# A change to a kernel

A Trainium2 kernel in raw Bass. Each change is traced through the code before it is run; then its result is given, and at the end why.

## The inputs

From the reference program:

~~~python
D_MODEL = 1024
BATCH = 1
SEQ = 1024
DEPTH = 1
DEC_BATCH = 8
DEC_SEQ = 4
PAST_LEN = 8192
PAGE_SIZE = 128
HEAD_DIM = 64
H_A = D_MODEL // 2 // HEAD_DIM
H_B = D_MODEL // 2 // HEAD_DIM
G_B = 2
R_B = H_B // G_B
H_TOTAL = H_A + H_B
D_MIX = H_TOTAL * HEAD_DIM
DILATED_PATTERNS = ((128, 1), (512, 4), (2048, 16))
A_WINDOW = 2048
BAND_BLOCK = 128
NSA_BLOCK = 64
NSA_TOPN = 16
NSA_WINDOW = 512
SEL_QCHUNK = 32
FORCE_SCORE = 1e4
N_BUCKETS = 32
BUCKET_MAX_DIST = 2048
D_FF = 2816
CONV_W = 3
EPS = 1e-6
NEG = -1e30
ATT_SCALE = HEAD_DIM ** -0.5
IN_SPLITS = (H_A * HEAD_DIM, H_A * HEAD_DIM, H_A * HEAD_DIM, H_B * HEAD_DIM) + (G_B * HEAD_DIM,) * 6 + (3 * H_B,)
N_IN = sum(IN_SPLITS)
kernel_name = 'hybrid_dilated_nsa_convffn_step'
~~~

The reference program's inputs, by name, type and shape:

~~~text
x_prompt: float32 [1, 1024, 1024]
x_sample: float32 [8, 4, 1024]
cache_a_k: float32 [1, 8, 2048, 8, 64]
cache_a_v: float32 [1, 8, 2048, 8, 64]
cache_win_k: float32 [1, 8, 512, 2, 64]
cache_win_v: float32 [1, 8, 512, 2, 64]
cache_cmp_k: float32 [1, 640, 128, 2, 64]
cache_cmp_v: float32 [1, 640, 128, 2, 64]
cache_slc_k: float32 [1, 640, 128, 2, 64]
cache_slc_v: float32 [1, 640, 128, 2, 64]
state_conv: float32 [1, 8, 2, 5632]
page_table: int32 [8, 64]
norm_attn: float32 [1, 1024]
w_in: float32 [1, 1024, 2840]
rel_bias: float32 [32, 16]
pe_cmp_k: float32 [1, 64, 64]
w_cmp_k1: float32 [1, 4096, 64]
w_cmp_k2: float32 [1, 64, 64]
pe_cmp_v: float32 [1, 64, 64]
w_cmp_v1: float32 [1, 4096, 64]
w_cmp_v2: float32 [1, 64, 64]
w_out: float32 [1, 1024, 1024]
norm_ffn: float32 [1, 1024]
w_up: float32 [1, 1024, 5632]
conv_w: float32 [1, 3, 5632]
conv_b: float32 [1, 5632]
w_down: float32 [1, 2816, 1024]
norm_final: float32 [1024]
~~~

## The kernel

This version passes the check below. Parts that the changes do not touch are left out, as marked.

~~~python
from contextlib import ExitStack
import numpy as np
import concourse.bass as bass
from concourse import mybir
F32 = mybir.dt.float32
I32 = mybir.dt.int32
ALU = mybir.AluOpType
ACT = mybir.ActivationFunctionType
AXX = mybir.AxisListType.X
P = 128
D = 1024
KC = D // P
SEQ = 1024
NB, NT = 8, 4
RS = NB * NT
ROWS = SEQ + RS
NTILE = SEQ // P + 1
# ... lines 18 to 25 left out
DFF = 2816
NFF = DFF // P
# ... lines 28 to 35 left out
def rows_of(t):
    return P if t < SEQ // P else RS
# ... lines 38 to 41 left out
    def sb(self, name, shape, dt=F32):
        return self.stack.enter_context(self.nc.sbuf_tensor(f"{self.stage}_{name}", shape, dt))
    def ps(self, name, shape):
        return self.stack.enter_context(self.nc.psum_tensor(f"{self.stage}_{name}", shape, F32))
    def sem(self, name):
        handle = self.nc.alloc_semaphore(name=f"{self.stage}_{name}")
        self.sems.append(handle)
        return handle
# ... lines 50 to 56 left out
    NS = 8
# ... lines 58 to 80 left out
def input_projection(nc, io, scr, pre):
# ... lines 82 to 84 left out
    NG = 3
# ... lines 86 to 97 left out
    NX = len(jobs)
# ... lines 99 to 172 left out
        sq = m.sb("sq", [P, 2, D])
        gain = m.sb("gain", [P, D])
# ... lines 175 to 177 left out
        ident = m.sb("ident", [P, P])
# ... lines 179 to 185 left out
        ss = m.sb("ss", [P, NTILE])
        ms = m.sb("ms", [P, NTILE])
        rms2 = m.sb("rms2", [P, NTILE])
        rstd = m.sb("rstd", [P, NTILE])
        ps = m.ps("ps", [P, NP, 512])
        xin = pre.ring[:, :, :, :].rearrange("p a t c -> p (a t c)")[:, 0:NTILE * D].rearrange("p (t n) -> p t n", t=NTILE)
# ... lines 192 to 196 left out
        s_x = [m.sem(f"x_loaded{g}") for g in range(NG)]
# ... lines 198 to 207 left out
        s_sq = m.sem("squares_summed")
        s_ms = m.sem("mean_square")
        s_rstd = m.sem("rstd")
        s_xn = m.sem("x_normed")
# ... lines 212 to 215 left out
        block = m.block()
# ... lines 217 to 436 left out
    (part, n), (step, cols) = x.ap
    cols //= tiles
    return bass.AP(x.tensor, x.offset + step * (cols - 1), [[part, n], [step * cols, tiles], [-step, cols]])
def prompt_attention(nc, io, scr, mixT, wo, cv, s_mix, s_wo, s_cvl):
    QT = SEQ // P
    NKIND = 3
    NIT = NKIND * 4
    U = NIT * QT
# ... lines 445 to 466 left out
        ident = m.sb("ident", [P, P])
# ... lines 468 to 496 left out
        s_tr = m.sem("probs_transposed")
# ... lines 498 to 505 left out
        block = m.block()
# ... lines 507 to 743 left out
def compress(nc, io, scr, pre):
# ... lines 745 to 748 left out
    NS = pre.NS
    NSTEP = (NPASS - 2) * NQ
    with ExitStack() as stack:
        m = Mem(nc, stack, "cmp")
        ident = m.sb("ident", [P, P])
# ... lines 754 to 758 left out
        half = m.sb("half", [P, 2, 512])
# ... lines 760 to 765 left out
        s_z = m.sem("zeroed")
        s_fd = m.sem("fold_ready")
        s_w2 = m.sem("second_weights_loaded")
        s_tr = m.sem("bank_transposed")
# ... lines 770 to 775 left out
        s_g = m.sem("gelu_done")
# ... lines 777 to 779 left out
        block = m.block()
# ... lines 781 to 824 left out
        def _(pe):
            def bank_free(u):
                if u >= 3:
                    wait_copied(pe, u - 3)
# ... lines 829 to 978 left out
def compressed_and_dilated(nc, io, scr, mixB, GB, Qb):
    QT = SEQ // P
# ... lines 981 to 985 left out
    NS = 7
    PER = 16 * (FAR + 2)
    with ExitStack() as stack:
        m = Mem(nc, stack, "cd")
        ident = m.sb("ident", [P, P])
# ... lines 991 to 1046 left out
        s_z = m.sem("zeroed")
# ... lines 1048 to 1081 left out
        block = m.block()
# ... lines 1083 to 1166 left out
        def _(pe):
# ... lines 1168 to 1173 left out
            def bank_free(u):
                if u >= 2:
                    wait_copied(u - 2)
# ... lines 1177 to 1339 left out
        def _(act):
# ... lines 1341 to 1357 left out
            for s in range(NB + 4):
                if s < NB:
                    key_copies(act, copy, d_ca, 0, s, 0)
                for g in range(2):
                    if s == 4 + 4 * g:
                        act.wait_ge(d_nm, g + 1)
                        nc.scalar.activation(PR[:, g, :], psS[:, 0:NK], ACT.Exp, bias=nm[:, g:g + 1], scale=1.0,
                                             accum_out=sm[:, g:g + 1]).then_inc(d_ex, 1)
# ... lines 1366 to 1378 left out
                if s == 1:
                    act.wait_ge(s_v, 6)
                    for t in range(2):
                        r = nc.scalar.activation(Ps[:, t, :], psX[:, 2, t * NBLK:t * NBLK + NBLK], ACT.Exp, bias=nms[:, t:t + 1], scale=1.0,
                                                 accum_out=sms[:, t:t + 1])
# ... lines 1384 to 1401 left out
        def _(dve):
# ... lines 1403 to 1479 left out
            for s in range(NB + 4):
                for g in range(2):
# ... lines 1482 to 1487 left out
                    if s == 7 + 4 * g:
# ... lines 1489 to 1491 left out
                        for h2 in range(2):
                            r = slice(h2 * HD, h2 * HD + HD)
                            at = flat[r, u % 2 * 512 + h2 * NT:u % 2 * 512 + h2 * NT + 1]
# ... lines 1495 to 1546 left out
def sample_selected(nc, io, scr, mixB, GB, Qb, idx):
# ... lines 1548 to 1550 left out
    N = 4 * 512
    LROW = N + NT
    NW = LW + NT
    with ExitStack() as stack:
        m = Mem(nc, stack, "sb")
        ident = m.sb("ident", [P, P])
# ... lines 1557 to 1560 left out
        work = m.sb("work", [P, 2 * LROW + 2 * N])
# ... lines 1562 to 1589 left out
        S = m.sb("S", [NB, 32])
# ... lines 1591 to 1613 left out
        s_tr = m.sem("bank_transposed")
# ... lines 1615 to 1617 left out
        s_z = m.sem("new_logits_cleared")
# ... lines 1619 to 1621 left out
        s_wl = m.sem("window_logits")
# ... lines 1623 to 1640 left out
        block = m.block()
# ... lines 1642 to 1644 left out
        def add(*key):
# ... lines 1646 to 1746 left out
        def _(pe):
            def bank_free(u):
                if u >= 3:
                    wait_copied(pe, u - 3)
            def replicate_bias():
                pe.wait_ge(s_h, 16 * NT)
                for c in range(NQ):
                    for j in range(4):
                        at = hist[:, 16 * c + 4 * j:16 * c + 4 * j + 1]
# ... lines 1756 to 1956 left out
        def _(act):
# ... lines 1958 to 1973 left out
            for b in range(NB + 1):
                for c in range(NQ):
                    if b < NB:
                        key_copies(act, True, copy, b, c)
                    if b == 0 and c == 0:
                        for w in range(2):
                            act.wait_ge(s_wn, 2 * w + 2)
                            nc.scalar.activation(LWn[:, w, :], LWn[:, w, :], ACT.Exp, bias=nmw[:, w:w + 1], scale=1.0,
                                                 accum_out=smw[:, w:w + 1]).then_inc(s_we, 1)
                    if b == 0 and c == 1:
                        window_prob_copies(act, True, copy)
                    if b >= 1 and c == 0:
                        act.wait_ge(s_nm, b)
                        x = L[(b - 1) % 2]
                        nc.scalar.activation(x, x, ACT.Exp, bias=nm[:, b - 1:b], scale=1.0,
                                             accum_out=sm[:, b - 1:b]).then_inc(s_ex, 1)
# ... lines 1990 to 1999 left out
        def _(dve):
# ... lines 2001 to 2079 left out
            dve.reciprocal(rS[:, :], S[:, :]).then_inc(s_rs, 1)
            dve.wait_ge(s_rs, 1)
            dve.tensor_tensor(esum[:, :].rearrange("p (j q) -> p j q", j=4), es[:, :].rearrange("p (j q) -> p j q", j=4),
                              rS[:, :].unsqueeze(1).to_broadcast([NB, 4, 32]), ALU.mult).then_inc(s_f, 1)
            u = use["weights",]
            dve.wait_ge(s_tr, u + 1)
# ... lines 2086 to 2088 left out
            dve.tensor_tensor(stackW[:, :, :], stack4[:, :].unsqueeze(1).to_broadcast([P, NB, 32]),
                              wg[:, :].unsqueeze(2).to_broadcast([P, NB, 32]), ALU.mult).then_inc(s_f, 1)
            dve.wait_ge(s_fp, 2)
            for w in range(2):
                r = dve.tensor_tensor(o1[:, w, :], psS[:, w, 0:NB * 32], GB[:, 1 + w, :], ALU.mult)
            r.then_inc(s_f, 1)
            for w in range(2):
                dve.wait_ge(s_f, 7 + w)
                dve.tensor_tensor(mixB[:, :], mixB[:, :], o1[:, w, :], ALU.add).then_inc(s_f, 1)
def ffn(nc, io, scr, G, mixT, wo, cv, s_mix, s_wo, s_cvl, s_moved):
# ... lines 2099 to 2107 stand in the diff
    down = [0, 1, 2, 3, 4, 5, 8, 6, 7]
# ... lines 2109 to 2147 stand in the diff
        s_x = [m.sem(f"x_loaded{i}") for i in range(3)]
        s_cv = m.sem("conv_transposed")
        s_cc = m.sem("conv_copied")
# ... lines 2151 to 2153 left out
        s_x1 = m.sem("half_added")
        s_sq = m.sem("squares_summed")
        s_ms = m.sem("mean_square")
        s_r2 = m.sem("mean_square_inverted")
        s_rs = m.sem("rstd")
        s_xn = m.sem("x_normed")
        s_tr = m.sem("half_transposed")
        s_ha = m.sem("half_copied_by_act")
# ... lines 2162 to 2170 stand in the diff
        s_cs = m.sem("state_kept")
        s_tc = m.sem("state_transposed")
# ... lines 2173 to 2180 stand in the diff
        s_dc = m.sem("down_parts_copied")
        s_da = m.sem("down_half_added")
        s_dsq = m.sem("down_squares_summed")
        s_dm = m.sem("down_mean_square")
        s_dr2 = m.sem("down_mean_square_inverted")
        s_drs = m.sem("down_rstd")
        s_y = m.sem("y_ready")
        s_st = [m.sem(f"y_stored{i}") for i in range(NX)]
# ... lines 2189 to 2194 stand in the diff
            return scr["x1"][t * P:t * P + rows_of(t), :]
        @block.sync
        def _(sp):
            def store_state(c):
                sp.wait_ge(s_tk, c + 1)
                for v in range(2):
                    for r0, r1, name in ((0, 2, "new_conv_p"), (2, NS, "new_conv_s")):
                        dst = io[name][:, v * DFF + 2 * c * P:v * DFF + 2 * c * P + 2 * P].rearrange("r (j n) -> r j n", j=2)
# ... lines 2203 to 2241 stand in the diff
            for i, t in enumerate(down):
                n = rows_of(t)
                sp.wait_ge(s_y, i + 1)
                dst = io["y_prompt"][t * P:t * P + n, :] if t < T8 else io["y_sample"][:, :]
                sp.dma_start(dst, x2[0:n, i % NX, :]).then_inc(s_st[i % NX], 16)
                if i + NX < NTILE:
                    sp.wait_ge(s_st[i % NX], 16 * (i // NX + 1))
                    t = down[i + NX]
                    sp.dma_start(x2[0:rows_of(t), i % NX, :], x1_rows(t)).then_inc(s_x2[i % NX], 16)
                if i == 4:
                    store_state(NST - 1)
            sp.wait_ge(s_ts, 64 * NST)
            sp.wait_ge(s_moved, 4 * (NB + 1) * 16)
            for i in range(NX):
                sp.wait_ge(s_st[i], 16 * len(range(i, NTILE, NX)))
        @block.tensor
        def _(pe):
            def out_parts():
                for half in range(2):
                    for k in range(KC):
                        o = RS * (k % 4)
# ... lines 2263 to 2266 left out
            def out_sum():
                pe.wait_ge(s_k4, 1)
                for half in range(2):
                    pe.wait_ge(s_sc, half + 1)
                    pe.matmul(ps[0:RS, half, :], stack4[:, :], part[:, half, :], start=True, stop=True).then_inc(s_op, 1)
            def out_tile(i):
                t = order[i]
                for half in range(2):
                    j = 2 * i + half
                    if j >= 6:
                        pe.wait_ge(s_x1, j - 5)
                    for k in range(KC):
                        mm = pe.matmul(ps[:, j % 6, :], mixT[:, k, t * P:t * P + P], wo[:, k, half * 512:half * 512 + 512],
                                       start=(k == 0), stop=(k == KC - 1))
                    mm.then_inc(s_op, 1)
            def transposes(i):
                n = rows_of(order[i])
                pe.wait_ge(s_xn, i + 1)
                pe.wait_ge(s_cc, 2)
                for half in range(2):
                    if i >= 1:
# ... lines 2288 to 2326 stand in the diff
                    for k in range(NFF):
                        mm = pe.matmul(ps[:, bank[i] + half, :], G[:, k, t * P:t * P + P],
                                       wd(k)[:, half * 512:half * 512 + 512], start=(k == 0), stop=(k == NFF - 1))
                    mm.then_inc(s_dp, 1)
            def down_parts():
                for half in range(2):
                    for k in range(NFF):
                        o = RS * (k % 4)
                        mm = pe.matmul(ps[o:o + RS, 2 + half, :], G[:, k, SEQ:ROWS], wd(k)[:, half * 512:half * 512 + 512],
                                       start=(k < 4), stop=(k >= NFF - 4), tile_position=(0, o))
                        if k >= NFF - 4:
                            mm.then_inc(s_dq, 1)
            def down_sum():
                for half in range(2):
                    pe.wait_ge(s_dc, half + 1)
                    pe.matmul(ps[0:RS, 2 + half, :], stack4[:, :], part2[:, half, :], start=True, stop=True).then_inc(s_dp, 1)
# ... lines 2343 to 2347 left out
            for u in range(2 * NFF):
                mm = pe.transpose(ps[:, 6 + u // NFF, (u % NFF) * NCV:(u % NFF) * NCV + NCV], cv[:, u * P:u * P + P],
# ... lines 2350 to 2352 left out
            for i in range(1, NTILE + 2):
                if i < NTILE:
                    out_tile(i)
# ... lines 2356 to 2364 stand in the diff
                for i in range(4):
                    t = down[i]
# ... lines 2367 to 2376 stand in the diff
                            mm.then_inc(s_dp, 1)
            pe.wait_ge(s_dsq, 2)
            down_tile(4)
# ... lines 2380 to 2386 stand in the diff
            down_tile(7)
            pe.wait_ge(s_tk, NST)
# ... lines 2389 to 2404 stand in the diff
                name, length = WINDOWS[n // NB]
# ... lines 2406 to 2416 stand in the diff
                act.dma_start(io[f"new_{name}_s"][:, LW - NT:LW, :],
                              scr["s_w"][:, h * P:h * P + P].rearrange("(b t) c -> b t c", t=NT)).then_inc(s_moved, 16)
            for half in range(2):
                act.wait_ge(s_sp, 4 * half + 4)
                nc.scalar.activation(part[:, half, :], ps[:, half, :], ACT.Copy).then_inc(s_sc, 1)
            for i in range(NTILE + 2):
                if i < NTILE:
                    n = rows_of(order[i])
# ... lines 2425 to 2467 stand in the diff
                nc.scalar.activation(ps[0:n, bank[i] + half, :], x2[0:n, i % NX, half * 512:half * 512 + 512], ACT.Square,
                                     accum_out=ss[0:n, 1 + half, i:i + 1]).then_inc(s_dsq, 1)
            def root(i):
                n = rows_of(down[i])
                act.wait_ge(s_dr2, i + 1)
                nc.scalar.activation(rstd[0:n, 1, i:i + 1], rms2[0:n, 1, i:i + 1], ACT.Sqrt).then_inc(s_drs, 1)
            for i in range(NTILE):
                if i == 4:
# ... lines 2476 to 2482 stand in the diff
        @block.vector
        def _(dve):
            dve.wait_ge(s_id, 16)
            dve.tensor_reduce(stack4[:, :], ident[:, :].rearrange("p (j n) -> p n j", j=4), AXX, ALU.add).then_inc(s_k4, 1)
            dve.wait_ge(s_cv, 1)
            for a in range(2):
                dve.tensor_copy(convT[:, a * NFF:a * NFF + NFF, :].rearrange("p u n -> p (u n)"),
                                ps[:, 6 + a, 0:NFF * NCV]).then_inc(s_cc, 1)
            dve.wait_ge(s_gn, 16)
            for i in range(NTILE + 2):
                if i < NTILE:
                    n = rows_of(order[i])
                    dve.wait_ge(s_x[i % 3], 16 * (i // 3 + 1))
                    if i >= 4:
                        dve.wait_ge(s_s1[i % 4], 16 * (i // 4))
                    for half in range(2):
# ... lines 2499 to 2505 stand in the diff
                    dve.reciprocal(rms2[0:n, 0, i:i + 1], ms[0:n, 0, i:i + 1]).then_inc(s_r2, 1)
# ... lines 2507 to 2542 stand in the diff
                x = x2[0:n, i % NX, :]
                dve.wait_ge(s_x2[i % NX], 16 * (i // NX + 1))
                for half in range(2):
                    dve.wait_ge(s_dp, 2 * i + half + 1)
                    c = slice(half * 512, half * 512 + 512)
                    dve.tensor_tensor(x[:, c], ps[0:n, bank[i] + half, :], x[:, c], ALU.add).then_inc(s_da, 1)
                    dve.wait_ge(s_dsq, 2 * i + half + 1)
                    if half == 0:
                        dve.tensor_scalar(ms[0:n, 1, i:i + 1], ss[0:n, 1, i:i + 1], 1.0 / D, EPS, ALU.mult, ALU.add).then_inc(s_dm, 1)
                    else:
                        dve.wait_ge(s_dm, 2 * i + 1)
                        dve.scalar_tensor_tensor(out=ms[0:n, 2, i:i + 1], in0=ss[0:n, 2, i:i + 1], scalar=1.0 / D,
                                                 in1=ms[0:n, 1, i:i + 1], op0=ALU.mult, op1=ALU.add).then_inc(s_dm, 1)
                dve.wait_ge(s_dm, 2 * i + 2)
# ... lines 2557 to 2563 stand in the diff
    with ExitStack() as stack:
        m = Mem(nc, stack, "sample")
        idx = m.sb("idx", [P, 4, NB], I32)
# ... lines 2567 to 2575 left out
    with ExitStack() as stack:
# ... lines 2577 to 2580 left out
        G = m.sb("G", [P, NFF, ROWS])
# ... lines 2582 to 2655 left out
    arrays, io = {}, {}
    for name, a in given.items():
        arrays[f"in_{name}"] = np.ascontiguousarray(a)
        io[name] = nc.dram_tensor(f"in_{name}", a.shape, mybir.dt.from_np(a.dtype), kind="ExternalInput").ap()
    for name, (shape, _) in OUTPUTS.items():
        io[name] = nc.dram_tensor(f"out_{name}", shape, F32, kind="ExternalOutput").ap()
# ... lines 2662 to 2665 left out
~~~

## The check

Each version is built for the chip and then run in the instruction-level simulator with its race detector on. The run must end, and the outputs must be finite and agree with the reference within bounds. A version can fail by a data race, a semaphore race, a deadlock, NaN or inf, wrong values, a read of memory that it has not written, or a refusal by the build. The simulator fills memory that was never written with NaN and refuses most reads of bytes that still belong to an earlier tile. The race detector takes semaphore waits and drains, with what follows from them, as order. Queue order serves between TensorE's matmuls and transposes, except in the row-tile case below; on another engine it does not order a compute instruction's write after an earlier compute instruction's read, whatever the distance. It also counts as data races, when nothing orders them, two engines on one PSUM bank and 32-partition quadrant, reads included; two matmuls from different row tiles of one tiling mode into one bank and quadrant; and two Pool instructions in which different Q7 cores both read or both write the same 16 partitions, the cores being counted from each operand's start partition. A wait on an engine's compute instruction covers its earlier compute instructions. Most reads of SBUF or PSUM bytes last written under another tensor's name are refused, padding included.

## Change 1, to the kernel above

~~~diff
--- before.py
+++ after.py
@@ -2099,9 +2099,9 @@
     NCV = 2 * NB + 4
     NS = 2 + 2 * NB
     T8 = SEQ // P
-    W3 = ROWS // 3
-    KA, KB = 7, 8
-    KL = NFF - KA - KB
+    H = ROWS // 2
+    H2 = H // 2
+    KH = KC // 2
     NX = 3
     NST = NFF // 2
     order = [8] + list(range(T8))
@@ -2109,39 +2109,61 @@
     bank = [0, 2, 4, 6, 0, 4, 2, 0, 6]
     with ExitStack() as stack:
         m = Mem(nc, stack, "ff")
-        hT = m.sb("hT", [P, KC, ROWS])
-        early = m.sb("early", [P, KA * D])
-        work = m.sb("work", [P, 2 * 2 * (SEQ + 2) + 2 * ROWS + 2 * 2 * D])
-        S = m.sb("S", [P, 2, 2, NB, NT + 2])
+        hx = m.sb("hx", [P, 7, KH, H])
+        aw = m.sb("aw", [P, 2, 7, KH, P])
+        work = m.sb("work", [P, 5 * D])
+        S = m.sb("S", [P, 2, NB, NT + 2])
         kept = m.sb("kept", [P, 2 * NFF * (NCV + NS)])
         ident = m.sb("ident", [P, P])
         stack4 = m.sb("stack4", [P, RS])
-        gain = m.sb("gain", [P, D])
         tail = m.sb("tail", [NS, 2, 2, P])
         ss = m.sb("ss", [P, 3, NTILE])
         ms = m.sb("ms", [P, 3, NTILE])
         rms2 = m.sb("rms2", [P, 2, NTILE])
         rstd = m.sb("rstd", [P, 2, NTILE])
         ps = m.ps("ps", [P, 8, 512])
-        x1 = early[:, 0:4 * D].rearrange("p (t n) -> p t n", t=4)
-        xn = early[:, 4 * D:6 * D].rearrange("p (t n) -> p t n", t=2)
-        xin = work[:, 0:3 * D].rearrange("p (t n) -> p t n", t=3)
-        sq = work[:, 3 * D:4 * D]
-        part = work[:, 4 * D:5 * D].rearrange("p (h n) -> p h n", h=2)
-        nu, nv = 2 * 2 * (SEQ + 2), 2 * ROWS
-        U = work[:, 0:nu].rearrange("p (a v n) -> p a v n", a=2, v=2)
-        C = work[:, nu:nu + nv].rearrange("p (v n) -> p v n", v=2)
-        wu = work[:, nu + nv:nu + nv + 4 * D].rearrange("p (a v k n) -> p a v k n", a=2, v=2, k=KC)
+        B11, T1, B21, T2, B22, T3, T4 = range(7)
+        A11, A12, S1, A22, S2, S3, S4 = range(7)
+        raw_a = {(0, 0): A11, (0, 1): A12, (1, 0): S1, (1, 1): A22}
+        raw_b = {(0, 0): B11, (0, 1): T3, (1, 0): B21, (1, 1): B22}
+        flat_hx = hx[:, :, :, :].rearrange("p b k n -> p (b k n)")
+        flat_aw = aw[:, :, :, :, :].rearrange("p a b k n -> p (a b k n)")
+        x1 = [flat_hx[:, at * KH * H + o * D:at * KH * H + o * D + D] for at in (T1, T2) for o in range(2)]
+        xn = [flat_hx[:, T4 * KH * H + o * D:T4 * KH * H + o * D + D] for o in range(2)]
+        sq = work[:, 0:D]
+        part = work[:, D:2 * D].rearrange("p (h n) -> p h n", h=2)
+        gain1 = work[:, 2 * D:3 * D]
+        xin = [work[:, 3 * D:4 * D], work[:, 4 * D:5 * D], flat_aw[:, 12 * KH * P:14 * KH * P]]
+        nu = 2 * (SEQ + 2)
+        U = work[:, 0:nu].rearrange("p (v n) -> p v n", v=2)
+        C0 = work[:, nu:nu + ROWS]
+        m1, m5, u2 = [work[:, nu + ROWS + i * H:nu + ROWS + i * H + H] for i in range(3)]
         convT = kept[:, 0:2 * NFF * NCV].rearrange("p (u n) -> p u n", n=NCV)
         cs = kept[:, 2 * NFF * NCV:2 * NFF * (NCV + NS)].rearrange("p (u n) -> p u n", n=NS)
-        x2 = work[:, KL * D:(KL + NX) * D].rearrange("p (t n) -> p t n", t=NX)
+        x2 = work[:, D:4 * D].rearrange("p (t n) -> p t n", t=NX)
+        gain2 = work[:, 4 * D:5 * D]
         part2 = kept[:, 0:D].rearrange("p (h n) -> p h n", h=2)
+        KA, KB, KL = 3, 14, 4
         def wd(k):
             if k < KA:
-                return early[:, k * D:k * D + D]
+                return flat_aw[:, k * D:k * D + D]
             if k < KA + KB:
-                return hT[:, :, :].rearrange("p k n -> p (k n)")[:, (k - KA) * D:(k - KA) * D + D]
-            return work[:, (k - KA - KB) * D:(k - KA - KB) * D + D]
+                return flat_hx[:, (k - KA) * D:(k - KA) * D + D]
+            if k < KA + KB + KL:
+                return flat_aw[:, (k - KB) * D:(k - KB) * D + D]
+            return work[:, 0:D]
+        PRODUCTS = {"M1": (A11, B11), "M5": (S1, T1), "M2": (A12, B21), "M6": (S2, T2), "M3": (S4, B22), "M7": (S3, T3),
+                    "M4": (A22, T4)}
+        names = list(PRODUCTS)
+        NM = len(names)
+        def through(x, j, g=1):
+            return 2 * (NM * j + names.index(x)) + g + 1
+        def bank_of(x, j, g):
+            return 2 * ((NM * j + names.index(x)) % 4) + g
+        def state_at(j):
+            if j == NFF - 1:
+                return NST - 2
+            return j // 2 - 2 if j >= 4 and j % 2 == 0 else None
         s_id = m.sem("ident_loaded")
         s_gn = m.sem("gain_loaded")
         s_k4 = m.sem("stack_ready")
@@ -2162,9 +2184,20 @@
         s_hd = m.sem("half_copied_by_dve")
         s_s1 = [m.sem(f"x1_stored{i}") for i in range(4)]
         s_wu = [m.sem(f"up_weights_loaded{i}") for i in range(2)]
-        s_up = m.sem("group_in_psum")
+        s_sa = m.sem("weight_block_summed")
+        s_sb = m.sem("row_block_summed")
+        s_pd = m.sem("product_in_psum")
         s_z = m.sem("edges_set")
-        s_u = m.sem("group_copied")
+        s_m1 = m.sem("m1_copied")
+        s_m5 = m.sem("m5_copied")
+        s_11 = m.sem("c11_ready")
+        s_u2 = m.sem("u2_ready")
+        s_m3 = m.sem("m3_added")
+        s_12 = m.sem("c12_ready")
+        s_u3 = m.sem("u3_ready")
+        s_22 = m.sem("c22_ready")
+        s_21 = m.sem("c21_ready")
+        taken = {"M1": s_m1, "M5": s_m5, "M2": s_11, "M6": s_u2, "M3": s_m3, "M7": s_u3, "M4": s_21}
         s_t = m.sem("convolution_step")
         s_si = m.sem("gate_through_silu")
         s_g = m.sem("gated")
@@ -2173,8 +2206,9 @@
         s_tk = m.sem("state_copied")
         s_ts = m.sem("state_stored")
         s_wa = m.sem("first_down_weights_loaded")
-        s_wb = [m.sem(f"down_weights_loaded{k}") for k in range(KB)]
-        s_wc = m.sem("last_down_weights_loaded")
+        s_wb = [m.sem(f"down_weights_loaded{k}") for k in range(KB // 2)]
+        s_wc = m.sem("late_down_weights_loaded")
+        s_wl = m.sem("last_down_weights_loaded")
         s_x2 = [m.sem(f"x1_loaded{i}") for i in range(NX)]
         s_dp = m.sem("down_half_in_psum")
         s_dq = m.sem("down_parts_in_psum")
@@ -2189,6 +2223,11 @@
         block = m.block()
         wup = io["w_up"].rearrange("(k p) (v n) -> p v k n", p=P, v=2)
         wdn = io["w_down"].rearrange("(j p) n -> p j n", p=P)
+        def columns(t, k):
+            c0, n = t * P, rows_of(t)
+            cut = min(max(H - c0, 0), n)
+            out = [(raw_b[k, 0], c0, 0, cut)] if cut else []
+            return out + ([(raw_b[k, 1], c0 + cut - H, cut, n - cut)] if cut < n else [])
         def x_rows(t):
             return io["x_prompt"][t * P:t * P + P, :] if t < T8 else io["x_sample"][:, :]
         def x1_rows(t):
@@ -2203,39 +2242,42 @@
                         sp.dma_start(dst, tail[r0:r1, :, v, :]).then_inc(s_ts, 16)
             for i in range(3):
                 t = order[i]
-                sp.dma_start(xin[0:rows_of(t), i, :], x_rows(t)).then_inc(s_x[i], 16)
+                sp.dma_start(xin[i][0:rows_of(t), :], x_rows(t)).then_inc(s_x[i], 16)
             sp.dma_start(ident[:, :], io["c_ident"][:, :]).then_inc(s_id, 16)
-            sp.dma_start(gain[:, :], io["norm_ffn"].partition_broadcast(P)).then_inc(s_gn, 16)
-            for a in range(2):
+            sp.dma_start(gain1, io["norm_ffn"].partition_broadcast(P)).then_inc(s_gn, 16)
+            def up_weights(j):
                 for v in range(2):
-                    sp.dma_start(wu[:, a, v, :, :], wup[:, v, :, a * P:a * P + P]).then_inc(s_wu[a], 16)
+                    at = raw_a[v, 0]
+                    sp.dma_start(aw[:, j % 2, at:at + 2, :, :].rearrange("p b k n -> p (b k) n"),
+                                 wup[:, v, :, j * P:j * P + P]).then_inc(s_wu[j % 2], 16)
+            up_weights(0)
+            up_weights(1)
             for i in range(NTILE):
                 sp.wait_ge(s_x1, 2 * i + 2)
                 t = order[i]
-                sp.dma_start(x1_rows(t), x1[0:rows_of(t), i % 4, :]).then_inc(s_s1[i % 4], 16)
+                sp.dma_start(x1_rows(t), x1[i % 4][0:rows_of(t), :]).then_inc(s_s1[i % 4], 16)
                 if i + 3 < NTILE:
                     t = order[i + 3]
-                    sp.dma_start(xin[0:rows_of(t), i % 3, :], x_rows(t)).then_inc(s_x[i % 3], 16)
+                    sp.dma_start(xin[i % 3][0:rows_of(t), :], x_rows(t)).then_inc(s_x[i % 3], 16)
             for j in range(2, NFF):
-                sp.wait_ge(s_up, 6 * (j - 1))
-                for v in range(2):
-                    sp.dma_start(wu[:, j % 2, v, :, :], wup[:, v, :, j * P:j * P + P]).then_inc(s_wu[j % 2], 16)
-                if j == 3:
-                    for i in range(4):
-                        sp.wait_ge(s_s1[i], 16 * len(range(i, NTILE, 4)))
-                    sp.wait_ge(s_tr, 2 * NTILE)
-                    for k in range(KA):
-                        sp.dma_start(wd(k), wdn[:, k, :]).then_inc(s_wa, 16)
-                    sp.dma_start(gain[:, :], io["norm_final"].partition_broadcast(P)).then_inc(s_gn, 16)
-                if j >= 4 and j % 2 == 0:
-                    store_state(j // 2 - 2)
-            sp.wait_ge(s_up, 6 * NFF)
-            for k in range(KA, KA + KB):
-                sp.dma_start(wd(k), wdn[:, k, :]).then_inc(s_wb[k - KA], 16)
+                sp.wait_ge(s_pd, through("M4", j - 2))
+                up_weights(j)
+                if j >= 6 and j % 2 == 0:
+                    store_state(j // 2 - 3)
+            store_state(NST - 3)
+            sp.wait_ge(s_pd, through("M4", NFF - 2))
+            for k in range(KA):
+                sp.dma_start(wd(k), wdn[:, k, :]).then_inc(s_wa, 16)
+            for i, x in enumerate(("M1", "M5", "M2", "M6", "M3", "M7", "M4")):
+                sp.wait_ge(s_pd, through(x, NFF - 1))
+                for k in range(KA + 2 * i, KA + 2 * i + 2):
+                    sp.dma_start(wd(k), wdn[:, k, :]).then_inc(s_wb[i], 16)
+            for k in range(KA + KB, KA + KB + KL):
+                sp.dma_start(wd(k), wdn[:, k, :]).then_inc(s_wc, 16)
             sp.wait_ge(s_g, NFF)
             sp.wait_ge(s_cs, 2 * NFF)
-            for k in range(KA + KB, NFF):
-                sp.dma_start(wd(k), wdn[:, k, :]).then_inc(s_wc, 16)
+            sp.dma_start(wd(NFF - 1), wdn[:, NFF - 1, :]).then_inc(s_wl, 16)
+            sp.dma_start(gain2, io["norm_final"].partition_broadcast(P)).then_inc(s_gn, 16)
             for i in range(NX):
                 sp.dma_start(x2[0:rows_of(down[i]), i, :], x1_rows(down[i])).then_inc(s_x2[i], 16)
             store_state(NST - 2)
@@ -2288,39 +2330,52 @@
                         pe.wait_ge(s_hd if half else s_ha, i)
                     for k in range(4):
                         kk = half * 4 + k
-                        mm = pe.transpose(ps[:, 6 + half, k * P:k * P + n], xn[0:n, i % 2, kk * P:kk * P + P], ident[0:n, 0:n])
+                        mm = pe.transpose(ps[:, 6 + half, k * P:k * P + n], xn[i % 2][0:n, kk * P:kk * P + P], ident[0:n, 0:n])
                     mm.then_inc(s_tr, 1)
-            def up_block(j):
-                pe.wait_ge(s_wu[j % 2], 32 * (j // 2 + 1))
-                for v in range(2):
-                    for g in range(3):
-                        b = v * 3 + g
-                        if j == 0:
-                            pe.wait_ge(s_x1, 2 * NTILE)
-                            pe.wait_ge(s_ha, NTILE)
-                            pe.wait_ge(s_hd, NTILE)
-                        else:
-                            pe.wait_ge(s_u, 6 * (j - 1) + b + 1)
-                        for k in range(KC):
-                            mm = pe.matmul(ps[:, b, 0:W3], wu[:, j % 2, v, k, :], hT[:, k, g * W3:g * W3 + W3],
-                                           start=(k == 0), stop=(k == KC - 1))
-                        mm.then_inc(s_up, 1)
-            def state(c):
+            def bank_free(n, g):
+                if n >= 4:
+                    pe.wait_ge(taken[names[(n - 4) % NM]], 2 * ((n - 4) // NM) + g + 1)
+            def product(x, j):
+                at, bt = PRODUCTS[x]
+                if x == "M1":
+                    pe.wait_ge(s_wu[j % 2], 32 * (j // 2 + 1))
+                    if j == 0:
+                        pe.wait_ge(s_ha, NTILE)
+                        pe.wait_ge(s_hd, NTILE)
+                if x == "M5":
+                    pe.wait_ge(s_sa, 4 * j + 2)
+                if x == "M6":
+                    pe.wait_ge(s_sa, 4 * j + 3)
+                if x == "M3":
+                    pe.wait_ge(s_sa, 4 * j + 4)
+                if j == 0 and x in ("M5", "M6", "M7", "M4"):
+                    pe.wait_ge(s_sb, {"M5": 1, "M7": 2, "M6": 3, "M4": 4}[x])
+                if x == "M2" and state_at(j) is not None:
+                    pe.wait_ge(s_tk, state_at(j) + 1)
+                for g in range(2):
+                    bank_free(NM * j + names.index(x), g)
+                    for k in range(KH):
+                        mm = pe.matmul(ps[:, bank_of(x, j, g), 0:H2], aw[:, j % 2, at, k, :], hx[:, bt, k, g * H2:g * H2 + H2],
+                                       start=(k == 0), stop=(k == KH - 1))
+                    mm.then_inc(s_pd, 1)
+            def state(c, b):
                 pe.wait_ge(s_cs, 4 * c + 4)
                 if c >= 1:
                     pe.wait_ge(s_tk, c)
                 for jj in range(2):
                     for v in range(2):
-                        mm = pe.transpose(ps[0:NS, 7, (2 * jj + v) * P:(2 * jj + v) * P + P],
+                        mm = pe.transpose(ps[0:NS, b, (2 * jj + v) * P:(2 * jj + v) * P + P],
                                           cs[:, v * NFF + 2 * c + jj, :], ident[:, :])
                 mm.then_inc(s_tc, 1)
             def down_weights(k):
                 if k < KA:
                     pe.wait_ge(s_wa, 16 * KA)
                 elif k < KA + KB:
-                    pe.wait_ge(s_wb[k - KA], 16)
+                    pe.wait_ge(s_wb[(k - KA) // 2], 32)
+                elif k < KA + KB + KL:
+                    pe.wait_ge(s_wc, 16 * KL)
                 else:
-                    pe.wait_ge(s_wc, 16 * KL)
+                    pe.wait_ge(s_wl, 16)
             def down_tile(i):
                 t = down[i]
                 for half in range(2):
@@ -2356,9 +2411,11 @@
                 if i >= 2:
                     transposes(i - 2)
             for j in range(NFF):
-                up_block(j)
-                if j >= 2 and j % 2 == 0:
-                    state(j // 2 - 1)
+                for x in names:
+                    if x == "M5" and state_at(j) is not None:
+                        bank_free(NM * j + names.index("M2"), 0)
+                        state(state_at(j), bank_of("M2", j, 0))
+                    product(x, j)
             for k in range(NFF):
                 down_weights(k)
                 pe.wait_ge(s_g, k + 1)
@@ -2367,10 +2424,7 @@
                     for half in range(2):
                         b = bank[i] + half
                         if k == 0:
-                            if b < 6:
-                                pe.wait_ge(s_u, 6 * (NFF - 1) + b + 1)
-                            else:
-                                pe.wait_ge(s_tk, NST - 1)
+                            bank_free(NM * NFF + (b // 2 - NM * NFF) % 4, half)
                         mm = pe.matmul(ps[:, b, :], G[:, k, t * P:t * P + P], wd(k)[:, half * 512:half * 512 + 512],
                                        start=(k == 0), stop=(k == NFF - 1))
                         if k == NFF - 1:
@@ -2380,7 +2434,7 @@
             pe.wait_ge(s_dsq, 4)
             down_parts()
             pe.wait_ge(s_dsq, 8)
-            state(NST - 1)
+            state(NST - 1, 7)
             down_tile(5)
             down_sum()
             pe.wait_ge(s_dsq, 10)
@@ -2389,16 +2443,31 @@
             down_tile(8)
         @block.gpsimd
         def _(pool):
+            def sums(j):
+                a = aw[:, j % 2, :, :, :].rearrange("p b k n -> p b (k n)")
+                pool.wait_ge(s_wu[j % 2], 32 * (j // 2 + 1))
+                if j == 1:
+                    pool.wait_ge(s_x1, 2 * NTILE)
+                pool.tensor_tensor(a[:, S3, :], a[:, A11, :], a[:, S1, :], ALU.subtract).then_inc(s_sa, 1)
+                pool.wait_ge(s_sa, 4 * j + 1)
+                pool.tensor_tensor(a[:, S1, :], a[:, S1, :], a[:, A22, :], ALU.add).then_inc(s_sa, 1)
+                pool.tensor_tensor(a[:, S2, :], a[:, A22, :], a[:, S3, :], ALU.subtract).then_inc(s_sa, 1)
+                pool.wait_ge(s_sa, 4 * j + 3)
+                pool.tensor_tensor(a[:, S4, :], a[:, A12, :], a[:, S2, :], ALU.subtract).then_inc(s_sa, 1)
+            sums(0)
             pool.wait_ge(s_x1, 2 * NTILE)
             pool.wait_ge(s_sq, NTILE)
-            pool.memset(U[:, :, :, 0:2], 0.0).then_inc(s_z, 1)
+            pool.memset(U[:, :, 0:2], 0.0).then_inc(s_z, 1)
+            sums(1)
             for j in range(NFF):
-                pool.wait_ge(s_u, 6 * j + 6)
+                if 1 <= j < NFF - 1:
+                    sums(j + 1)
                 for v in range(2):
+                    pool.wait_ge(s_22 if v else s_12, j + 1)
                     u = j + v * NFF
-                    pool.tensor_copy(cs[:, u, 0:2], U[:, j % 2, v, SEQ:SEQ + 2])
+                    pool.tensor_copy(cs[:, u, 0:2], U[:, v, SEQ:SEQ + 2])
                     pool.tensor_copy(cs[:, u, 2:NS].rearrange("p (b t) -> p b t", t=2),
-                                     S[:, j % 2, v, :, NT:NT + 2]).then_inc(s_cs, 1)
+                                     S[:, v, :, NT:NT + 2]).then_inc(s_cs, 1)
         @block.scalar
         def _(act):
             def move(n):
@@ -2406,11 +2475,11 @@
                 b = n % NB
                 act.dma_start(io[f"new_{name}_s"][b, 0:length - NT, :],
                               io[f"cache_{name}"][b, NT:length, :]).then_inc(s_moved, 16)
-            def copy_state(c):
+            def copy_state(c, b):
                 act.wait_ge(s_tc, c + 1)
                 if c >= 1:
                     act.wait_ge(s_ts, 64 * c)
-                nc.scalar.activation(tail[:, :, :, :].rearrange("p j v n -> p (j v n)"), ps[0:NS, 7, :], ACT.Copy).then_inc(s_tk, 1)
+                nc.scalar.activation(tail[:, :, :, :].rearrange("p j v n -> p (j v n)"), ps[0:NS, b, :], ACT.Copy).then_inc(s_tk, 1)
             act.dma_start(io["new_a_k_s"][:, LA - NT:LA, :], scr["s_ak"].rearrange("(b t) c -> b t c", t=NT)).then_inc(s_moved, 16)
             act.dma_start(io["new_a_v_s"][:, LA - NT:LA, :], scr["s_av"].rearrange("(b t) c -> b t c", t=NT)).then_inc(s_moved, 16)
             for h, name in enumerate(("win_k", "win_v")):
@@ -2425,43 +2494,37 @@
                     act.wait_ge(s_x1, 2 * i + 2)
                     if i >= 1:
                         act.wait_ge(s_sq, i)
-                    nc.scalar.activation(sq[0:n, :], x1[0:n, i % 4, :], ACT.Square, accum_out=ss[0:n, 0, i:i + 1]).then_inc(s_sq, 1)
+                    nc.scalar.activation(sq[0:n, :], x1[i % 4][0:n, :], ACT.Square, accum_out=ss[0:n, 0, i:i + 1]).then_inc(s_sq, 1)
                     act.wait_ge(s_r2, i + 1)
                     nc.scalar.activation(rstd[0:n, 0, i:i + 1], rms2[0:n, 0, i:i + 1], ACT.Sqrt).then_inc(s_rs, 1)
                 if i >= 2:
                     t = order[i - 2]
                     n = rows_of(t)
                     act.wait_ge(s_tr, 2 * (i - 2) + 1)
-                    nc.scalar.activation(hT[:, 0:4, t * P:t * P + n],
-                                         ps[:, 6, :].rearrange("p (k n) -> p k n", k=4)[:, :, 0:n], ACT.Copy).then_inc(s_ha, 1)
+                    for block, c0, o, w in columns(t, 0):
+                        r = nc.scalar.activation(hx[:, block, :, c0:c0 + w],
+                                                 ps[:, 6, :].rearrange("p (k n) -> p k n", k=4)[:, :, o:o + w], ACT.Copy)
+                    r.then_inc(s_ha, 1)
             for j in range(NFF):
                 if j < 2 * NB:
                     move(j)
                 elif j < 2 * NB + 4:
                     for x in range(4):
                         move(2 * NB + 4 * (j - 2 * NB) + x)
-                a = j % 2
-                if j >= 2:
-                    act.wait_ge(s_t, 6 * (j - 1))
-                    act.wait_ge(s_cs, 2 * (j - 1))
-                if j == 0:
-                    act.wait_ge(s_cc, 2)
-                for v in range(2):
-                    u = j + v * NFF
-                    for g in range(3):
-                        b = v * 3 + g
-                        act.wait_ge(s_up, 6 * j + b + 1)
-                        if g < 2:
-                            nc.scalar.activation(U[:, a, v, 2 + g * W3:2 + g * W3 + W3], ps[:, b, 0:W3], ACT.Copy).then_inc(s_u, 1)
-                        else:
-                            nc.scalar.activation(U[:, a, v, 2 + g * W3:2 + SEQ], ps[:, b, 0:SEQ - g * W3], ACT.Copy)
-                            nc.scalar.activation(S[:, a, v, :, 0:2], convT[:, u, 0:2 * NB].rearrange("p (b t) -> p b t", t=2), ACT.Copy)
-                            nc.scalar.activation(S[:, a, v, :, 2:NT + 2],
-                                                 ps[:, b, SEQ - g * W3:W3].rearrange("p (b t) -> p b t", t=NT), ACT.Copy).then_inc(s_u, 1)
-                act.wait_ge(s_t, 6 * j + 6)
-                nc.scalar.activation(C[:, 0, :], C[:, 0, :], ACT.Silu).then_inc(s_si, 1)
-                if j >= 2 and j % 2 == 0:
-                    copy_state(j // 2 - 1)
+                for g in range(2):
+                    act.wait_ge(s_pd, through("M1", j, g))
+                    if j:
+                        act.wait_ge(s_u2, 2 * j)
+                    nc.scalar.activation(m1[:, g * H2:g * H2 + H2], ps[:, bank_of("M1", j, g), 0:H2], ACT.Copy).then_inc(s_m1, 1)
+                if state_at(j) is not None:
+                    copy_state(state_at(j), bank_of("M2", j, 0))
+                for g in range(2):
+                    act.wait_ge(s_pd, through("M5", j, g))
+                    if j:
+                        act.wait_ge(s_22, j)
+                    nc.scalar.activation(m5[:, g * H2:g * H2 + H2], ps[:, bank_of("M5", j, g), 0:H2], ACT.Copy).then_inc(s_m5, 1)
+                act.wait_ge(s_t, 6 * j + 3)
+                nc.scalar.activation(C0, C0, ACT.Silu).then_inc(s_si, 1)
             def squares(i, half):
                 n = rows_of(down[i])
                 act.wait_ge(s_da, 2 * i + half + 1)
@@ -2476,7 +2539,7 @@
                     for half in range(2):
                         act.wait_ge(s_dq, 4 * half + 4)
                         nc.scalar.activation(part2[:, half, :], ps[:, 2 + half, :], ACT.Copy).then_inc(s_dc, 1)
-                    copy_state(NST - 1)
+                    copy_state(NST - 1, 7)
                 squares(i, 0)
                 squares(i, 1)
                 root(i)
@@ -2499,7 +2562,7 @@
                         j = 2 * i + half
                         dve.wait_ge(s_op, j + 1)
                         c = slice(half * 512, half * 512 + 512)
-                        dve.tensor_tensor(x1[0:n, i % 4, c], ps[0:n, j % 6, :], xin[0:n, i % 3, c], ALU.add).then_inc(s_x1, 1)
+                        dve.tensor_tensor(x1[i % 4][0:n, c], ps[0:n, j % 6, :], xin[i % 3][0:n, c], ALU.add).then_inc(s_x1, 1)
                     dve.wait_ge(s_sq, i + 1)
                     dve.tensor_scalar(ms[0:n, 0, i:i + 1], ss[0:n, 0, i:i + 1], 1.0 / D, EPS, ALU.mult, ALU.add).then_inc(s_ms, 1)
                     dve.wait_ge(s_ms, i + 1)
@@ -2507,36 +2570,115 @@
                     dve.wait_ge(s_rs, i + 1)
                     if i >= 2:
                         dve.wait_ge(s_tr, 2 * (i - 1))
-                    dve.scalar_tensor_tensor(out=xn[0:n, i % 2, :], in0=x1[0:n, i % 4, :], scalar=rstd[0:n, 0, i:i + 1],
-                                             in1=gain[0:n, :], op0=ALU.mult, op1=ALU.mult).then_inc(s_xn, 1)
+                    dve.scalar_tensor_tensor(out=xn[i % 2][0:n, :], in0=x1[i % 4][0:n, :], scalar=rstd[0:n, 0, i:i + 1],
+                                             in1=gain1[0:n, :], op0=ALU.mult, op1=ALU.mult).then_inc(s_xn, 1)
                 if i >= 2:
                     t = order[i - 2]
                     n = rows_of(t)
                     dve.wait_ge(s_tr, 2 * (i - 2) + 2)
-                    dve.tensor_copy(hT[:, 4:8, t * P:t * P + n],
-                                    ps[:, 7, :].rearrange("p (k n) -> p k n", k=4)[:, :, 0:n]).then_inc(s_hd, 1)
+                    for block, c0, o, w in columns(t, 1):
+                        r = dve.tensor_copy(hx[:, block, :, c0:c0 + w],
+                                            ps[:, 7, :].rearrange("p (k n) -> p k n", k=4)[:, :, o:o + w])
+                    r.then_inc(s_hd, 1)
+            for i in range(4):
+                dve.wait_ge(s_s1[i], 16 * len(range(i, NTILE, 4)))
+            dve.wait_ge(s_tr, 2 * NTILE)
+            dve.wait_ge(s_ha, NTILE)
+            dve.wait_ge(s_hd, NTILE)
+            hb = hx[:, :, :, :].rearrange("p b k n -> p b (k n)")
+            dve.tensor_tensor(hb[:, T1, :], hb[:, T3, :], hb[:, B11, :], ALU.subtract).then_inc(s_sb, 1)
+            dve.wait_ge(s_sb, 1)
+            dve.tensor_tensor(hb[:, T3, :], hb[:, B22, :], hb[:, T3, :], ALU.subtract).then_inc(s_sb, 1)
+            dve.tensor_tensor(hb[:, T2, :], hb[:, B22, :], hb[:, T1, :], ALU.subtract).then_inc(s_sb, 1)
+            dve.wait_ge(s_sb, 3)
+            dve.tensor_tensor(hb[:, T4, :], hb[:, B21, :], hb[:, T2, :], ALU.subtract).then_inc(s_sb, 1)
             dve.wait_ge(s_z, 1)
-            for j in range(NFF):
-                a = j % 2
-                for v in range(2):
-                    u = j + v * NFF
-                    n = j * 6 + v * 3
-                    dve.wait_ge(s_u, j * 6 + v * 3 + 3)
-                    tap = lambda k: convT[:, u, 2 * NB + k:2 * NB + k + 1]
-                    Cs = C[:, v, SEQ:ROWS].rearrange("p (b t) -> p b t", t=NT)
-                    if j >= 1:
+            half = lambda g: slice(g * H2, g * H2 + H2)
+            top = H - RS
+            def c11(j):
+                for g in range(2):
+                    dve.wait_ge(s_pd, through("M2", j, g))
+                    dve.wait_ge(s_m1, 2 * j + g + 1)
+                    dve.tensor_tensor(U[:, 0, 2 + g * H2:2 + g * H2 + H2], ps[:, bank_of("M2", j, g), 0:H2], m1[:, half(g)],
+                                      ALU.add).then_inc(s_11, 1)
+            def add_u2(j):
+                for g in range(2):
+                    dve.wait_ge(s_pd, through("M6", j, g))
+                    dve.wait_ge(s_m1, 2 * j + g + 1)
+                    dve.tensor_tensor(u2[:, half(g)], ps[:, bank_of("M6", j, g), 0:H2], m1[:, half(g)], ALU.add).then_inc(s_u2, 1)
+            def c12(j):
+                if j:
+                    dve.wait_ge(s_cs, 2 * j - 1)
+                dve.tensor_copy(S[:, 0, :, 0:2], convT[:, j, 0:2 * NB].rearrange("p (b t) -> p b t", t=2))
+                dve.wait_ge(s_u2, 2 * j + 2)
+                for g in range(2):
+                    dve.wait_ge(s_pd, through("M3", j, g))
+                    n = H2 - g * RS
+                    at = 2 + H + g * H2
+                    b = bank_of("M3", j, g)
+                    r = dve.tensor_tensor(U[:, 0, at:at + n], ps[:, b, 0:n], u2[:, g * H2:g * H2 + n], ALU.add)
+                    if g:
+                        r = dve.tensor_tensor(S[:, 0, :, 2:NT + 2], ps[:, b, n:H2].rearrange("p (b t) -> p b t", t=NT),
+                                              u2[:, top:H].rearrange("p (b t) -> p b t", t=NT), ALU.add)
+                    r.then_inc(s_m3, 1)
+                dve.wait_ge(s_m3, 2 * j + 2)
+                dve.wait_ge(s_m5, 2 * j + 2)
+                dve.tensor_tensor(U[:, 0, 2 + H:2 + SEQ], U[:, 0, 2 + H:2 + SEQ], m5[:, 0:top], ALU.add)
+                dve.tensor_tensor(S[:, 0, :, 2:NT + 2], S[:, 0, :, 2:NT + 2], m5[:, top:H].rearrange("p (b t) -> p b t", t=NT),
+                                  ALU.add).then_inc(s_12, 1)
+            def add_u3(j):
+                for g in range(2):
+                    dve.wait_ge(s_pd, through("M7", j, g))
+                    dve.tensor_tensor(u2[:, half(g)], ps[:, bank_of("M7", j, g), 0:H2], u2[:, half(g)], ALU.add).then_inc(s_u3, 1)
+            def c22(j):
+                if j:
+                    dve.wait_ge(s_cs, 2 * j)
+                dve.tensor_copy(S[:, 1, :, 0:2], convT[:, NFF + j, 0:2 * NB].rearrange("p (b t) -> p b t", t=2))
+                dve.wait_ge(s_u3, 2 * j + 2)
+                dve.tensor_tensor(U[:, 1, 2 + H:2 + SEQ], u2[:, 0:top], m5[:, 0:top], ALU.add)
+                dve.tensor_tensor(S[:, 1, :, 2:NT + 2], u2[:, top:H].rearrange("p (b t) -> p b t", t=NT),
+                                  m5[:, top:H].rearrange("p (b t) -> p b t", t=NT), ALU.add).then_inc(s_22, 1)
+            def c21(j):
+                for g in range(2):
+                    dve.wait_ge(s_pd, through("M4", j, g))
+                    dve.tensor_tensor(U[:, 1, 2 + g * H2:2 + g * H2 + H2], ps[:, bank_of("M4", j, g), 0:H2], u2[:, half(g)],
+                                      ALU.add).then_inc(s_21, 1)
+            def convolve(j, v):
+                u = j + v * NFF
+                n = j * 6 + v * 3
+                tap = lambda k: convT[:, u, 2 * NB + k:2 * NB + k + 1]
+                out = G[:, j, :] if v else C0
+                Cs = out[:, SEQ:ROWS].rearrange("p (b t) -> p b t", t=NT)
+                if v:
+                    dve.wait_ge(s_21, 2 * j + 2)
+                    dve.wait_ge(s_22, j + 1)
+                else:
+                    dve.wait_ge(s_11, 2 * j + 2)
+                    dve.wait_ge(s_12, j + 1)
+                    if j:
                         dve.wait_ge(s_g, j)
-                    dve.tensor_scalar(C[:, v, 0:SEQ], U[:, a, v, 0:SEQ], tap(0), tap(3), ALU.mult, ALU.add)
-                    dve.tensor_scalar(Cs, S[:, a, v, :, 0:NT], tap(0), tap(3), ALU.mult, ALU.add).then_inc(s_t, 1)
-                    for k in (1, 2):
-                        dve.wait_ge(s_t, n + k)
-                        dve.scalar_tensor_tensor(out=C[:, v, 0:SEQ], in0=U[:, a, v, k:k + SEQ], scalar=tap(k),
-                                                 in1=C[:, v, 0:SEQ], op0=ALU.mult, op1=ALU.add)
-                        dve.scalar_tensor_tensor(out=Cs, in0=S[:, a, v, :, k:k + NT], scalar=tap(k),
-                                                 in1=Cs, op0=ALU.mult, op1=ALU.add).then_inc(s_t, 1)
+                dve.tensor_scalar(out[:, 0:SEQ], U[:, v, 0:SEQ], tap(0), tap(3), ALU.mult, ALU.add)
+                dve.tensor_scalar(Cs, S[:, v, :, 0:NT], tap(0), tap(3), ALU.mult, ALU.add).then_inc(s_t, 1)
+                for k in (1, 2):
+                    dve.wait_ge(s_t, n + k)
+                    dve.scalar_tensor_tensor(out=out[:, 0:SEQ], in0=U[:, v, k:k + SEQ], scalar=tap(k),
+                                             in1=out[:, 0:SEQ], op0=ALU.mult, op1=ALU.add)
+                    dve.scalar_tensor_tensor(out=Cs, in0=S[:, v, :, k:k + NT], scalar=tap(k),
+                                             in1=Cs, op0=ALU.mult, op1=ALU.add).then_inc(s_t, 1)
+            def gated(j):
                 dve.wait_ge(s_si, j + 1)
                 dve.wait_ge(s_t, j * 6 + 6)
-                dve.tensor_tensor(G[:, j, :], C[:, 0, :], C[:, 1, :], ALU.mult).then_inc(s_g, 1)
+                dve.tensor_tensor(G[:, j, :], C0, G[:, j, :], ALU.mult).then_inc(s_g, 1)
+            for j in range(NFF):
+                c11(j)
+                add_u2(j)
+                c12(j)
+                convolve(j, 0)
+                add_u3(j)
+                c22(j)
+                c21(j)
+                convolve(j, 1)
+                gated(j)
             dve.wait_ge(s_gn, 32)
             for i in range(NTILE):
                 n = rows_of(down[i])
@@ -2557,7 +2699,7 @@
                 dve.reciprocal(rms2[0:n, 1, i:i + 1], ms[0:n, 2, i:i + 1]).then_inc(s_dr2, 1)
                 dve.wait_ge(s_drs, i + 1)
                 dve.scalar_tensor_tensor(out=x, in0=x, scalar=rstd[0:n, 1, i:i + 1],
-                                         in1=gain[0:n, :], op0=ALU.mult, op1=ALU.mult).then_inc(s_y, 1)
+                                         in1=gain2[0:n, :], op0=ALU.mult, op1=ALU.mult).then_inc(s_y, 1)
 def hybrid_step(nc, io, scr):
     kernel_stack = ExitStack()
     s_moved = kernel_stack.enter_context(nc.semaphore("windows_moved"))
~~~

### Trace

**Step 1. Inventory, in diff order.**
- Constants: H=528, H2=264, KH=4.
- Buffers: `hT`, `early` and `gain` go; `hx`, `aw`, a smaller `work` and a smaller `S` come. `x1`, `xn`, `sq`, `part`, `gain1`, `xin`, `U`, `C0`, `m1`, `m5`, `u2`, `x2`, `gain2` become views.
- `wd` gets four ranges; `PRODUCTS`, `through`, `bank_of`, `state_at` appear.
- `s_up` and `s_u` are replaced by `s_sa`, `s_sb`, `s_pd` and per-product counters; `s_wl` is added.
- `columns`; SP load order and state stores.
- PE: seven products a trip, state transposes in M2's bank, new first waits for the down banks.
- Pool: weight sums. ACT: M1 and M5 copies, Silu on `C0`. DVE: row sums, recombination, convolution into `G`.

**Step 2. Space.** Old changed buffers: 33792+28672+41248+768+4096 = 108576 B. New: `hx` 59136, `aw` 28672, `work` 20480, `S` 384 = 108672 B. Growth is 96 B. With `G` 92928, `kept` 6688, `tail` 2048, `ident` 512, `stack4` 128 and 360 of statistics the sum is 211336 B, against about 208 KiB = 212992 B by the Trainium skill's SBUF page. Enclosing lines are left out, so the full total cannot be formed from the print; the visible part leaves about 1,500 B.

**Step 3. Early views.** A block of `hx` is 2112 floats. `x1` takes 2048 of T1 and of T2, `xn` 2048 of T4. Raw rows go to blocks 0, 5, 2, 4, so none overlap. `xin[2]` is `flat_aw` 6144..7168, which is S3 and S4 of slot 1. `up_weights(1)` fills 3584..5632, and `sums(1)` follows `pool.wait_ge(s_x1, 2 * NTILE)`. In `work`: `sq` 0, `part` 1024, `gain1` 2048, two `xin` to 5120; later `u2` ends at 3108+3*528=4692. `columns(4,0)`: c0=512, cut=16, giving columns 512..528 of B11 and 0..112 of T3. `columns(8,0)` gives 496..528. Complete.

**Step 4. Algebra, given that slots are rewritten.** Pool: S3=A11-A21, S1=A21+A22, S2=A22-S3=S1-A11, S4=A12-S2. DVE: T1=B12-B11, T3=B22-B12, T2=B22-T1, T4=B21-T2. C11=M1+M2. C12=M1+M6+M3+M5. U3=M1+M6+M7, C22=U3+M5. C21=U3+M4: U3 - A22*(T2-B21) is the usual form, and T4 carries the opposite sign, so the plus is right.

**Step 5. In-place sums.** Does Pool's write of S1 pass the earlier read of S1? `pool.wait_ge(s_sa, 4 * j + 1)` stands between. S2's sum needs S3 (same wait); S4's waits for 4j+3. Refill of a slot waits for M4(j-2), and PE waited for `s_sa` 4(j-2)+4 before M3(j-2), so Pool's reads are done. DVE's T3 overwrite waits for `s_sb` 1 and T4 for 3. `x1` stores, `xn` reads and both copiers are covered by `s_s1`, `s_tr`, `s_ha`, `s_hd`. PE waits for T1, T3, T2, T4 at 1, 2, 3, 4.

**Step 6. First use of banks.** `up_block`'s wait on `s_x1` is removed. M1(0) waits for `s_hd` 9; DVE issues that at i=10, after the last `x1` sum at i=8, and a wait covers earlier instructions. With M1(0)'s wait for `s_ha` 9, which covers ACT's reads of bank 6, banks 0..7 are therefore free. ACT's first `m1` write, over `xin[0]`, follows `s_pd` 1 and inherits this.

**Step 7. Bank rotation.** j=0: M1 0/1, M5 2/3, M2 4/5, M6 6/7, M3 0/1 after `s_m1`, M7 after `s_m5`, M4 after `s_11`. n=7 (M1 of j=1) maps to n=3, `s_u2` 1 and 2. Each counter rises twice per trip, so 2*((n-4)//7)+g+1 fits. In `c12`, g=1 reads PSUM twice and increments on the second, which covers both. Down phase, NM*NFF=154: bank pairs 0..3 give n=156, 157, 154, 155, hence tenants 152 (M7), 153 (M4), 150 (M6), 151 (M3), the last ones.

**Step 8. States.** j=4→0, j=20→8, j=21→9. `state(9)` needs `s_cs` 40, met after trip 19. The transpose into M2's bank first does `bank_free` for g=0 (M7 of j-1), and M2 waits for `s_tk`. Can ACT stick on `s_ts`? j=6: copy 1 needs store 0, which SP issues in its j=6 trip after M4(4). j=21: copy 9 needs store 8; `store_state(NST - 3)` precedes the wait for M4(20), and SP's j=21 trip needs only M4(19). No cycle. Copy 10 needs store 9, issued before the y loop.

**Step 9. Middle trip, j=10, DVE and its partners.** `m1` rewrite waits for `s_u2` 20, after both DVE readers of trip 9. `m5` waits for `s_22` 10, after `c12` and `c22` of trip 9. `c11` writes U[0] columns 2..530 while Pool may read 1024..1026: disjoint. `c12` waits for `s_cs` 19, Pool's v=0 copy of trip 9; `c22` waits for 20. DVE rereads and overwrites of `U`, `S`, `u2` across trips are separated by `gated`'s wait on `s_t` 6j+6. Inside the trip `add_u3` overwrites `u2`; `c12` read it under `s_m3`, waited at 2j+2. `C0` is rewritten only after `s_g` j. `s_t` is 6j+3 when Silu starts. Tail split: g=1 writes 232 columns at 794, ending at 1026, and samples take 232..264 with `u2[496:528]`.

**Step 10. G written earlier.** `convolve(j, 1)` writes `G[:, j, :]` before gating. Any input tiles sharing `G` are left out, but DVE has waited for `s_tr` 18, past all PE projections and conv transposes. The gate multiplies in place after `s_t`.

**Step 11. Down weights.** k<3 uses slot 0 floats 0..3072 after M4(20). Pair i fills `hx` 2048i..2048i+2048, inside blocks up to i, and waits for the product reading block i (order M1,M5,M2,M6,M3,M7,M4 = blocks 0..6). k=17..20 covers `flat_aw` 3072..7168 after M4(21). k=21, `x2` and `gain2` follow `s_g` 22 and `s_cs` 44. Counts 48, 32, 64, 16 match the waits.

**Step 12. Python scope.** `block` as a loop name is local to the ACT and DVE functions. `half` becomes a lambda after its loops, is used by helpers called before the later `for half`, then is rebound. Harmless.

**Step 13. Forecast.** No fault was found. The riskiest new access is the state transpose into M2's bank with SP's shifted stores; `pe.wait_ge(s_tk, state_at(j) + 1)` and the early `store_state(NST - 3)` close it. What remains is unseen space and fp32 rounding of the recombination, small here. The version should pass.

Verdict before the run: it passes the check (chance of passing: 86 in 100).

### Result

The version passed the check. It also gave the right result on a Trainium2 chip.

## Why change 1 passed

A near version deadlocked:

~~~text
DeadlockException: Deadlock detected!
simulate(): machine quiescent with 10 timeline(s) still parked — deadlock:
  Core 0: PE waits for ACT, ACT waits for SP, SP waits for PE.
  Core 0: PE is stuck at I-17624 (EventSemaphore, just before kernel.py:2358): ff_state_copied (Sem148) is 9 and must be >= 10. ACT I-18860 (Activation, kernel.py:2482) would add 1, but ACT is stuck at it; 1 more instruction would add to it.
  Core 0: ACT is stuck at I-18860 (Activation, kernel.py:2482): ff_state_stored (Sem149) is 512 and must be >= 576. SP I-15605 (DMACopy, kernel.py:2242) would add 16, but comes 20 instructions after I-15579, where SP is stuck; 11 more instructions would add to it.
[cut]
~~~

From that version to this one:

~~~diff
--- before.py
+++ after.py
@@ -2265,4 +2265,5 @@
                 if j >= 6 and j % 2 == 0:
                     store_state(j // 2 - 3)
+            store_state(NST - 3)
             sp.wait_ge(s_pd, through("M4", NFF - 2))
             for k in range(KA):
@@ -2280,5 +2281,4 @@
             for i in range(NX):
                 sp.dma_start(x2[0:rows_of(down[i]), i, :], x1_rows(down[i])).then_inc(s_x2[i], 16)
-            store_state(NST - 3)
             store_state(NST - 2)
             for i, t in enumerate(down):
~~~

The new schedule puts state transposes in M2's bank, so PE, ACT and SP form a ring around each state. At j=21, `state_at(j)` returns NST - 2 = 9. M2 therefore waits for `s_tk` 10. ACT's `copy_state` of 9 waits for `s_ts` 64*9 = 576, the stores 0 to 8. SP's loop issues `store_state(j // 2 - 3)` for even j from 6 to 20, which is 0 to 7, or 512. Store 8 must leave SP before it waits for M2 of trip 21 or any later product. `store_state(NST - 3)`, placed before `sp.wait_ge(s_pd, through("M4", NFF - 2))`, does that. It needs only `s_tk` 9, from trip 20.

The near version issued store 8 after the loop over `through(x, NFF - 1)`. Its message shows the ring: `ff_state_copied` 9 of 10 on PE, `ff_state_stored` 512 of 576 on ACT, and SP waiting for PE. SP's exact wait is not printed; it is likely `through("M2", NFF - 1)`, since M1 and M5 of trip 21 precede M2's wait. The deciding rule comes from the code: an engine's waits hold back its later instructions, so a store cannot sit behind a product that depends on it. The message confirms it.

The trace in hindsight. The forecast was right. Step 8 decided it: it named copy 9's need for store 8, noted that `store_state(NST - 3)` comes before the wait for M4(20), and found that SP's j=21 trip needs only M4(19). Those counts hold. 

Step 10 rested partly on left-out lines for whatever shares `G`. Step 2 could not form the full space total. Step 13 guessed that the rounding of the recombination was small. The pass settles that the build found space and that the values stay within bounds in the simulator; the chip run also gave the right result.

To carry over. When a PSUM hand-off is moved into a bank that a later product reuses, run the last, irregular trip by hand through all engines. Check that the store that frees the staging tile is issued before its queue waits for a product that depends on that store.
